# A change to a kernel

A Trainium2 kernel in Tile. Each change is traced through the code before it is run; then its result is given, and at the end why.

## The inputs

From the reference program:

~~~python
D_MODEL = 1024
BATCH = 1
SEQ = 1024
DEPTH = 2
N_META = 16
CHUNK = 64
N_PAD = (-N_META) % CHUNK
DN_HEADS = 4
DN_HEAD_DIM = 128
DN_WIDTH = DN_HEADS * DN_HEAD_DIM
SC_GROUPS = 4
SC_WIDTH = D_MODEL - DN_WIDTH
MIX_WIDTH = DN_WIDTH + SC_WIDTH
DN_CONV = 3
SC_CONV = 3
D_FF = ((-(-8 * D_MODEL // 3) + 255) // 256) * 256
RMS_EPS = 1e-6
L2_EPS = 1e-6
IN_SIZES = (3 * DN_WIDTH, DN_WIDTH, 2 * DN_HEADS, 2 * DN_HEADS, SC_WIDTH, SC_WIDTH, SC_WIDTH)
IN_WIDTH = 4 * DN_WIDTH + 4 * DN_HEADS + 3 * SC_WIDTH
kernel_name = "hymba_gdn_shortconv_encoder"
_drawn_inputs = setup_inputs
def setup_inputs(seed: int = 0) -> dict:
    key = jax.random.key(seed)
    ks = jax.random.split(key, 16)
    f32 = jnp.float32
    x = jax.random.normal(ks[0], (BATCH, SEQ, D_MODEL), f32)
    meta_tokens = jax.random.normal(ks[1], (N_META, D_MODEL), f32)
    norm1_w = 1.0 + 0.01 * jax.random.normal(ks[2], (DEPTH, D_MODEL), f32)
    w_in = jax.random.normal(ks[3], (DEPTH, D_MODEL, IN_WIDTH), f32) * D_MODEL ** -0.5
    conv_qkv_w = jax.random.normal(ks[4], (DEPTH, DN_CONV, 3 * DN_WIDTH), f32) * DN_CONV ** -0.5
    a_log = jnp.log(jax.random.uniform(ks[5], (DEPTH, 2, DN_HEADS), f32, minval=1.0, maxval=16.0))
    dt = jnp.exp(jax.random.uniform(ks[6], (DEPTH, 2, DN_HEADS), f32,
                                    minval=math.log(1e-3), maxval=math.log(1e-1)))
    dt_bias = dt + jnp.log(-jnp.expm1(-dt))
    dn_norm_w = 1.0 + 0.01 * jax.random.normal(ks[7], (DEPTH, DN_HEAD_DIM), f32)
    sc_conv_w = jax.random.normal(ks[8], (DEPTH, SC_CONV, SC_WIDTH), f32) * SC_CONV ** -0.5
    w_out = jax.random.normal(ks[9], (DEPTH, MIX_WIDTH, D_MODEL), f32) * MIX_WIDTH ** -0.5
    norm2_w = 1.0 + 0.01 * jax.random.normal(ks[10], (DEPTH, D_MODEL), f32)
    w_gate_up = jax.random.normal(ks[11], (DEPTH, D_MODEL, 2 * D_FF), f32) * D_MODEL ** -0.5
    w_down = jax.random.normal(ks[12], (DEPTH, D_FF, D_MODEL), f32) * D_FF ** -0.5
    final_norm_w = 1.0 + 0.01 * jax.random.normal(ks[13], (D_MODEL,), f32)
    return {"x": x, "meta_tokens": meta_tokens, "norm1_w": norm1_w, "w_in": w_in,
            "conv_qkv_w": conv_qkv_w, "a_log": a_log, "dt_bias": dt_bias,
            "dn_norm_w": dn_norm_w, "sc_conv_w": sc_conv_w, "w_out": w_out,
            "norm2_w": norm2_w, "w_gate_up": w_gate_up, "w_down": w_down,
            "final_norm_w": final_norm_w}
def setup_inputs(seed=0):
    import zlib
    import numpy as np
    out = dict(_drawn_inputs(seed))
    spreads = {}
    factors = {'meta_tokens': 2.865,
     'norm1_w': 3.116,
     'dn_norm_w': 8.0,
     'norm2_w': 6.153,
     'final_norm_w': 5.486}
    for name, (base, spread) in spreads.items():
        noise = np.random.default_rng([zlib.crc32(name.encode()), seed]).standard_normal(out[name].shape)
        drawn = base * np.exp(spread * noise) if base else spread * noise
        out[name] = __import__('jax').numpy.asarray(drawn.astype(out[name].dtype))
    for name, factor in factors.items():
        out[name] = (out[name] * factor).astype(out[name].dtype)
    return out
~~~

## The kernel

This version passes the check below. Parts that the changes do not touch are left out, as marked.

~~~python
from contextlib import ExitStack
import concourse.bass as bass
import concourse.tile as tile
from concourse import mybir
from concourse._compat import with_exitstack
F32 = mybir.dt.float32
F32R = mybir.dt.float32r
BF16 = mybir.dt.bfloat16
AF = mybir.ActivationFunctionType
ALU = mybir.AluOpType
DEPTH = 2
D = 1024
KT = 8
NMETA = 16
L = 1040
H = 4
HD = 128
FT = 22
# ... lines 19 to 32 left out
def trunk(ctx: ExitStack, tc: tile.TileContext, xT, w_in, w_ba, w_out, w_gu, w_dn,
          par_d, alog_d, dtb_d, cst_d, eye_d, out):
    nc = tc.nc
    sb = ctx.enter_context(tc.tile_pool(name="sb", bufs=1))
    wp = ctx.enter_context(tc.tile_pool(name="wp", bufs=3))
    dram = ctx.enter_context(tc.tile_pool(name="dram", bufs=1, space=bass.MemoryType.DRAM))
    psp = ctx.enter_context(tc.tile_pool(name="psp", bufs=2, space=bass.MemoryType.PSUM))
    cnt = [0]
    def nm(p):
        cnt[0] += 1
        return f"{p}_{cnt[0]}"
    def big(tag, dt=F32):
        return sb.tile([128, 4, L], dt, tag=tag, name=nm(tag))
    def row(tag, dt=F32, bufs=1):
        return sb.tile([128, L], dt, tag=tag, bufs=bufs, name=nm(tag))
    def t2k(tag):
        return sb.tile([128, 4, 128], F32, tag="ck2", bufs=5, name=nm(tag))
    def c4k(tag="c"):
        return sb.tile([128, L], F32, tag="c", bufs=2, name=nm(tag))
    def bank(tag):
        return psp.tile([128, 512], F32, tag=tag, bufs={"acc": 3, "a": 1, "f": 2, "b": 2}[tag], name=nm("p" + tag))
    def pa():
        return bank("a")
# ... lines 56 to 62 left out
    def after(ins, prev):
        if prev is not None:
            tc.add_manual_dep(ins.ins, prev.ins.name, dep, reason="order")
        return ins
    def at_prio(p):
        tc.cur_priority = p
    mm = nc.tensor.matmul
    act = nc.scalar.activation
    tt = nc.vector.tensor_tensor
    stt = nc.vector.scalar_tensor_tensor
    ts = nc.vector.tensor_scalar
    ptt = nc.gpsimd.tensor_tensor
    dma = nc.sync.dma_start
    adma = nc.scalar.dma_start
# ... lines 77 to 98 left out
    def wsplit(src, hi, lo, raw=None):
        kk = src.shape[1]
# ... lines 101 to 105 left out
    def wload(src, nk):
        res = []
        step = min(nk, WK)
        for k0 in range(0, nk, step):
            kk = min(step, nk - k0)
# ... lines 111 to 117 left out
    ends_ = []
    def dense(ws, xs, chunks, evac, pool=None, order=None):
        for (n0, n1) in chunks:
            n = n1 - n0
            ps = (pool or pacc)()
            K = len(xs)
# ... lines 124 to 149 left out
        return stt(out=xl, in0=h, scalar=wcol, in1=xh.bitcast(F32), op0=ALU.mult, op1=ALU.subtract)
    def add_sq(h, ss, first, add=nc.vector.tensor_tensor, dve=False, prev=None):
# ... lines 152 to 168 left out
    def finish_bc(ss, n0, n1, dst, ps=None, r=None):
        e = (n1 - n0) // 4
        sums = ps is None
        ps = bank("a") if sums else ps
# ... lines 173 to 176 left out
        nc.vector.reciprocal(out=r, in_=r)
# ... lines 178 to 182 left out
    S = [(("a0", "a1", "a2"), "a3"), (("b0", "b1", "b2"), "b3")]
    def new_x(tags):
        (t0, t1, t2), r = tags
        A, B, C = big(t0, F32R), big(t1, F32R), big(t2, F32R)
# ... lines 187 to 203 left out
        for m0, m1 in groups:
# ... lines 205 to 223 left out
        return tt(out=sqs[i], in0=hv[m], in1=hv[m], op=ALU.mult)
    def first_sums():
        order = (0, 4, 1, 5, 2, 6, 3, 7)
        for i0 in (0, 2, 4, 6):
            ready = [square(i, order[i]) for i in (i0, i0 + 1)]
            for i in (i0, i0 + 1):
                for j in range(4):
                    one = mm(fps[32 * j:32 * j + 32, 0:260], ones[:, 0:32], sqs[i][:, 260 * j:260 * j + 260], start=(i == 0), stop=(i == KT - 1), skip_group_check=True)
# ... lines 232 to 234 left out
    ident = sb.tile([128, 128], F32, name="ident")
# ... lines 236 to 245 left out
    tt(out=sel2, in0=ident[:, 0:16], in1=ident[:, 32:48], op=ALU.add)
    for j in (2, 3):
        tt(out=sel2, in0=sel2, in1=ident[:, 32 * j:32 * j + 16], op=ALU.add)
# ... lines 249 to 256 left out
    for l in range(DEPTH):
        last = l == DEPTH - 1
        X, Y = S[l % 2], S[1 - l % 2]
# ... lines 260 to 262 left out
        base = tc.cur_priority
# ... lines 264 to 278 left out
        def conv(src, dst, wc, prev=None):
            after(act(out=dst, in_=src, func=AF.Copy, scale=pcol(wc + 1)), prev)
            stt(out=dst[:, 1:L], in0=src[:, 0:L - 1], scalar=pcol(wc), in1=dst[:, 1:L], op0=ALU.mult, op1=ALU.add)
            stt(out=dst[:, 0:L - 1], in0=src[:, 1:L], scalar=pcol(wc + 2), in1=dst[:, 0:L - 1], op0=ALU.mult, op1=ALU.add)
        szd = dram.tile([4, 128, L], F32, name=nm("szd"))
        yd = dram.tile([4, 128, L], F32, name=nm("yd"))
        vkd = dram.tile([9, 128, 2, 512], F32, name=nm("vkd"))
        aqd = dram.tile([9, 2, 128, 512], F32, name=nm("aqd"))
        gd = dram.tile([72, 128], F32, name=nm("gd"))
        rnd = dram.tile([8, L], F32, name=nm("rnd"))
        od = dram.tile([9, 128, 512], F32, name=nm("od"))
        hd = dram.tile([KT, 128, L], F32, name=nm("hd"))
        m0d = dram.tile([2, 2, 4, 16, 16], F32, name=nm("m0d"))
        rsd = [dram.tile([4, 260], F32, name=nm("rsd")) for _ in range(2)]
        off = sb.tile([128, 2, 128], F32, tag="off", name=nm("off"))
        dma(off.rearrange("p a b -> p (a b)"), cst_d[:, C_NF:C_NF + 256])
        gt = big("P0")
# ... lines 296 to 303 left out
        def gate_rows():
            for (n0, n1) in FULL:
                ps = pacc()
                for k in range(KT):
                    j = k % 4
                    mm(ps[32 * j:32 * j + 32, :n1 - n0], wb[:, k, :], hrows[k][:, n0:n1], start=(k < 4), stop=(k > 3), skip_group_check=True)
                act(out=bat[:, n0:n1], in_=ps[:, :n1 - n0], func=AF.Copy)
        def gates():
            tt(out=bat, in0=bat, in1=rstd, op=ALU.mult)
            ps = bank("b")
            for c in range(9):
                s0 = 0 if c == 0 else 16 + 128 * (c - 1)
                mm(ps[:, c * 16:(c + 1) * 16], bat[:, s0:s0 + 128], sel2, start=True, stop=True)
            def small(n):
                return sb.tile([128, 2, 9, 4], F32, tag=n, name=nm(n))
            def fl(t):
                return t.rearrange("p a b c -> p (a b c)")
            g, negG, nGb, negE, gl, bkd = (small(n) for n in ("g", "negG", "nGb", "negE", "gl", "bkd"))
# ... lines 322 to 324 left out
            for d in range(2):
                tt(out=sv[0][:, 36 * d:36 * d + 36].rearrange("p (c h) -> p c h", c=9), in0=psv[:, :, 1, 4 * d:4 * d + 4],
                   in1=dtb[:, l, 4 * d:4 * d + 4].unsqueeze(1).to_broadcast([128, 9, 4]), op=ALU.add)
                ts(out=sv[0][:, 72 + 36 * d:108 + 36 * d].rearrange("p (c h) -> p c h", c=9), in0=psv[:, :, 0, 4 * d:4 * d + 4], scalar1=-1.0, scalar2=None, op0=ALU.mult)
            act(out=sv[1], in_=sv[0], func=AF.Abs)
            act(out=sv[1], in_=sv[1], func=AF.Exp, scale=-1.0)
            ts(out=sv[2], in0=sv[1], scalar1=2.0, scalar2=None, op0=ALU.add)
            nc.vector.reciprocal(out=sv[2], in_=sv[2])
            tt(out=sv[1], in0=sv[1], in1=sv[2], op=ALU.mult)
            tt(out=sv[2], in0=sv[1], in1=sv[1], op=ALU.mult)
            ts(out=sv[3], in0=sv[2], scalar1=1.0 / 17.0, scalar2=None, op0=ALU.mult)
            for q in (15, 13, 11, 9, 7, 5, 3):
                stt(out=sv[3], in0=sv[3], scalar=1.0 / q, in1=sv[2], op0=ALU.add, op1=ALU.mult)
            stt(out=sv[3], in0=sv[3], scalar=1.0, in1=sv[1], op0=ALU.add, op1=ALU.mult)
            ts(out=sv[0], in0=sv[0], scalar1=0.0, scalar2=None, op0=ALU.max)
            stt(out=sv[0], in0=sv[3], scalar=2.0, in1=sv[0], op0=ALU.mult, op1=ALU.add)
            nA = scr[:, 600:608]
            act(out=nA, in_=alog[:, l, :], func=AF.Exp)
            ts(out=nA, in0=nA, scalar1=-1.0, scalar2=None, op0=ALU.mult)
            for d in range(2):
                tt(out=g[:, d], in0=sv[0][:, 36 * d:36 * d + 36].rearrange("p (c h) -> p c h", c=9),
                   in1=nA[:, 4 * d:4 * d + 4].unsqueeze(1).to_broadcast([128, 9, 4]), op=ALU.mult)
                ts(out=g[:, d, 0, :], in0=g[:, d, 0, :], scalar1=mask16, scalar2=None, op0=ALU.mult)
            psG = bank("b")
            for d in range(2):
                mm(psG[:, 36 * d:36 * d + 36], (utri, ltri)[d], fl(g)[:, 36 * d:36 * d + 36], start=True, stop=True)
            mm(psG[:, 72:144], ones, fl(g), start=True, stop=True)
            ts(out=fl(negG), in0=psG[:, 0:72], scalar1=-1.0, scalar2=None, op0=ALU.mult)
            psT = bank("b")
            nc.tensor.transpose(psT[0:72, 0:128], fl(negG), ident)
            grows = gt[0:72, 2, 0:128]
            nc.vector.tensor_copy(grows, psT[0:72, 0:128])
            dma(gd, grows)
            tt(out=fl(nGb), in0=fl(negG), in1=sv[0][:, 72:144], op=ALU.subtract)
            act(out=fl(negE), in_=psG[:, 0:72], func=AF.Exp)
            ts(out=fl(negE), in0=fl(negE), scalar1=-1.0, scalar2=None, op0=ALU.mult)
# ... lines 361 to 366 stand in the diff
        def normalise(dst, l2, r):
            r4 = row(Y[1] + "f")[:, 0:260]
            act(out=r4, in_=l2[:, 0:260], func=AF.Sqrt, scale=1.0, bias=epsc)
            nc.vector.reciprocal(out=r4, in_=r4)
            for h in range(H):
                qdma(rnd[r + h].rearrange("(a c) -> a c", a=4), r4.rearrange("(a b) c -> a b c", b=32)[:, h, :])
            for h in range(H):
                bc = c4k("bc")
                qdma(bc, rnd[r + h].partition_broadcast(128))
                tt(out=dst[:, h, :], in0=dst[:, h, :], in1=bc, op=ALU.mult)
        def k_out(c, prev):
            n = 16 if c == 0 else 128
# ... lines 379 to 394 stand in the diff
        metas = []
        def chunk_g(c):
            if not Pd:
                Pd.extend(sb.tile([128, 4 * L], F32, tag=f"P{d}", name=nm("P")) for d in range(2))
                Pv.extend(p[:, 0:4096].rearrange("p (q i) -> p q i", i=128) for p in Pd)
                p_ = sb.tile([128, 4 * L], F32, tag=Y[0][2], name=nm("ptm"))
                ptm.extend(p_[:, 512 * i:512 * i + 512].rearrange("p (h i) -> p h i", h=4) for i in range(8))
            n, s0 = span(c)
            for d in (dirs0 if c == 0 else (0, 1)):
                gr = ptm[(2 * c + d) % 8]
                adma(gr[0:n, :, 0:n], gd[36 * d + 4 * c:36 * d + 4 * c + 4, 0:n].partition_broadcast(n))
# ... lines 406 to 430 stand in the diff
                            r0, r1, a0, a1 = (0, s, s, 16) if d == 0 else (s + 1, 16, 0, s + 1)
                            sh = [4, r1 - r0, a1 - a0]
# ... lines 433 to 452 stand in the diff
            tile_ = big(Y[0][2]).rearrange("p a b -> p (a b)")
            inv["W"], inv["X"] = tile_[:, 0:2048], tile_[:, 2048:4096]
            W, Xi = (inv[n].rearrange("p (d a b) -> p d a b", d=2, a=32) for n in "WX")
            dg = [c4k("x")[:, 0:1024].rearrange("p (a b) -> p a b", a=32) for _ in range(2)]
            for d in range(2):
                dma(Xi[:, d], eye_d)
                for b in range(4):
                    act(out=dg[d][B[b]], in_=Pv[d][B[b], :, B[b]], func=AF.Copy)
                nc.vector.transpose(out=W[:, d] if d == 0 else W[:, d].rearrange("p r c -> p c r"), in_=dg[d].rearrange("p q i -> p i q"))
        def substitute():
            W, Xi = (inv[n].rearrange("p (d a b) -> p d a b", d=2, a=32) for n in "WX")
            Tm = c4k("Tm")
            for j in range(0, 31):
# ... lines 466 to 468 left out
                tt(out=Xi[:, :, j + 1:32, 0:j + 1], in0=Xi[:, :, j + 1:32, 0:j + 1], in1=t, op=ALU.subtract)
        def invert():
# ... lines 471 to 473 left out
            for d in range(2):
                rows, cols = (Xi[:, d], Xi[:, d].rearrange("p i c -> p c i"))[::1 - 2 * d]
                nc.vector.transpose(out=XB[d].rearrange("p q c -> p c q"), in_=cols)
                nc.vector.transpose(out=ZB[:, d].rearrange("p q i -> p i q"), in_=rows)
                for b in range(4):
                    act(out=Pv[d][B[b], :, B[b]], in_=ZB[B[b], d], func=AF.Copy)
# ... lines 480 to 483 left out
            for d, f, s in (pairs[0], pairs[2]):
                fo, so = 32 * (f % 2), 32 * (s % 2)
                nc.vector.tensor_copy(XF[B[f], :, fo:fo + 32], XB[d][B[f]])
                nc.vector.tensor_copy(XF[B[s], :, so:so + 32], XB[d][B[s]])
                nc.vector.memset(XF[B[f], :, so:so + 32], 0.0)
            halves = [slice(0, 16), slice(16, 32)]
            H64 = [slice(0, 64), slice(64, 128)]
            kw = dict(start=True, stop=True, skip_group_check=True)
            def view(t, c):
                return t.rearrange("p (q c) -> p q c", c=c)
            def first():
                pss = [view(bank("f"), 32) for _ in halves]
                def turn(q):
                    out = []
                    for i in range(2):
                        out += [mm(pss[i][B[s ^ 2 * i], q, :], Pv[d][B[f], 16 * i + q, B[s]], XB[d][B[f], 16 * i + q, :], **kw) for (d, f, s) in pairs]
                    return out
                low(lambda: [turn(q) for q in range(16)][0][0], True)
                act(out=QS[:, halves[0], :], in_=pss[0], func=AF.Copy, scale=-1.0)
                act(out=QS[H64[0], halves[1], :], in_=pss[1][H64[1]], func=AF.Copy, scale=-1.0)
                act(out=QS[H64[1], halves[1], :], in_=pss[1][H64[0]], func=AF.Copy, scale=-1.0)
            def second_third(qs):
                ps2, ps3 = (view(bank(t), 32) for t in "bf")
                def turn(q):
                    out = [mm(ps2[B[f], q - qs.start, :], QS[B[s], q, :], Pv[d][B[s], q, B[s]], **kw) for (d, f, s) in pairs]
                    return out + [mm(ps3[B[s], q - qs.start, :], Pv[d][B[s], q, B[s]], QS[B[s], q, :], **kw) for (d, f, s) in (pairs[0], pairs[2])]
                low(lambda: [turn(q) for q in range(qs.start, qs.stop)][0][0], True)
                for d, f, s in (pairs[0], pairs[2]):
                    fo = 32 * (f % 2)
                    nc.vector.tensor_copy(XF[B[s], qs, fo:fo + 32], ps3[B[s]])
                for i, (d, f, s) in enumerate(pairs):
                    if i % 2:
                        act(out=Pv[d][B[f], qs, B[s]], in_=ps2[B[f]], func=AF.Copy)
                    else:
                        nc.vector.tensor_copy(Pv[d][B[f], qs, B[s]], ps2[B[f]])
            eights = [slice(8 * i, 8 * i + 8) for i in range(4)]
            def fourth():
                pss = [view(bank("fb"[i % 2]), 64) for i in range(4)]
                def turns(i):
                    out = []
                    for q in range(8):
                        for j in (i, i + 1):
                            for d in range(2):
                                F_, S_ = H64[d], H64[1 - d]
                                out.append(mm(pss[j][S_ if j == i else F_, q, :], Pv[d][F_, 8 * j + q, S_], XF[F_, 8 * j + q, :], **kw))
                    return out
                low(lambda: [turns(i) for i in (0, 2)][0][0], True)
                for j in range(4):
                    if j % 2 == 0:
                        act(out=XS[:, eights[j], :], in_=pss[j], func=AF.Copy, scale=-1.0)
                    else:
                        act(out=XS[H64[0], eights[j], :], in_=pss[j][H64[1]], func=AF.Copy, scale=-1.0)
                        ts(out=XS[H64[1], eights[j], :], in0=pss[j][H64[0]], scalar1=-1.0, scalar2=None, op0=ALU.mult)
            def fifth():
                pss = [view(bank("fb"[i % 2]), 64) for i in range(4)]
                def turns(i):
                    out = []
                    for q in range(8):
                        for j in (i, i + 1):
                            for d in range(2):
                                F_, S_ = H64[d], H64[1 - d]
                                out.append(mm(pss[j][F_ if j == i else S_, q, :], XS[S_, 8 * j + q, :], Pv[d][S_, 8 * j + q, S_], **kw))
                    return out
                low(lambda: [turns(i) for i in (0, 2)][0][0], True)
                for j in range(4):
                    for d in range(2):
                        F_, S_ = H64[d], H64[1 - d]
                        to, ps = Pv[d][F_, eights[j], S_], pss[j][F_ if j % 2 == 0 else S_]
                        if d == 0:
                            act(out=to, in_=ps, func=AF.Copy)
                        else:
                            nc.vector.tensor_copy(to, ps)
            return [first, None, lambda: second_third(halves[0]), lambda: second_third(halves[1]), None, fourth, None, fifth]
        l2s = {}
        def sums(which, q, sq_):
            if which not in l2s:
                l2s[which] = bank("f")
            for j, (n0, n1) in enumerate([(260 * j, 260 * j + 260) for j in range(4)]):
                one = mm(l2s[which][32 * j:32 * j + 32, :n1 - n0], sel[:, 3 - q:35 - q], sq_[:, n0:n1], start=(q == 0), stop=(q == 3), skip_group_check=True)
                if j == 0:
                    after(one, last_mm[0])
            if q == 3 and which == "k":
                normalise(KTt, l2s["k"], 4)
            elif q == 3:
                query_lengths(l2s["q"])
        def query_lengths(l2):
            r4 = t2k("r4").rearrange("p a b -> p (a b)")[:, 0:260]
# ... lines 571 to 585 stand in the diff
            act(out=buf, in_=row_, func=AF.Square)
            jobs.append(lambda: sums(which, q, buf))
        seq = (4, 5, 6, 7, 0, 1, 2, 3)
        opened = []
        gate_weights()
        if l > 0:
            gate_rows()
        if l == 0:
            opened = [trow(), trow()]
            ws = [pre.pop(4), pre.pop(5)]
            for n0n1 in FULL:
                for t, w, pool in zip(opened, ws, (None, lambda: bank("f"))):
                    dense(w, x, [n0n1], to_row_late(t), pool)
                    if n0n1[1] == L and pool is None:
                        first_sums()
                        gate_rows()
        for pos, i in enumerate(seq):
            hh = pos % 4
            if pos == 2:
                evp[0] = base - 60000
# ... lines 606 to 614 left out
            dst = (QT if i < 4 else KTt)[:, hh, :]
            if l == 0 and pos == 0:
                pre[seq[2]] = wload(w_in[l, seq[2]], KT)
            conv(t, dst, P_CV + 3 * i, whi_done[0] if l == 0 and pos == 0 else None)
            if i >= 4:
                lengths("k", hh, dst, t)
            if pos == 2:
                g, negG, nGb, negE, gl, bkd = gates()
# ... lines 623 to 628 left out
        for hh in range(4):
            lengths("q", hh, QT[:, hh, :], c4k("sq"))
# ... lines 631 to 635 left out
        mmp[0] = base + 1000000
        def z_tile(m):
            t = trow()
            inproj(12 + m, to_row(t), chunks=ochunks)
            t = t[:, o0:L]
            act(out=t, in_=t, func=AF.Silu)
            ts(out=t, in0=t, scalar1=pcol(P_DN), scalar2=None, op0=ALU.mult)
            dma(szd[m][:, o0:L], t)
        def low(f, hold=False):
            here = tc.cur_priority
            at_prio(mmp[0])
            one = f()
            if hold:
                after(one, last_mm[0])
            mmp[0] = tc.cur_priority
            at_prio(here)
# ... lines 652 to 665 stand in the diff
                    low(lambda: nc.tensor.transpose(ps[:, c * 128:(c + 1) * 128], vt[:, 128 * c:128 * c + 128], ident))
                act(out=vt, in_=ps, func=AF.Copy)
                adma(vkd[c0:c0 + 4, :, 0, i * 128:(i + 1) * 128].rearrange("c p e -> p c e"), vt.rearrange("p (c e) -> p c e", c=4))
        ca = [0, 1, 8, 2, 7, 3, 6, 4, 5]
        for i in range(4):
            t = trow()
            inproj(8 + i, to_row(t))
            v = trow() if i % 2 == 0 else row(Y[1] + "f")
            conv(t, v, P_CV + 3 * (8 + i))
            act(out=v, in_=v, func=AF.Silu)
            jobs.extend([lambda i=i, v=v, c0=c0: v_store(i, v, c0) for c0 in (0, 1, 5)])
        def sc_tile(i):
# ... lines 678 to 697 left out
        for j, q in enumerate((4, 5, 0, 6, 7, 1, 2, 3)):
# ... lines 699 to 710 left out
        top = tc.cur_priority
        rec = sb.tile([128, 4 * L], F32, tag=Y[0][2], name=nm("rec"))
        O = QT
        St = [t2k("S") for _ in range(2)]
        qso = [t2k("qs") for _ in range(2)]
        vvs = [c4k("vv") for _ in range(2)]
        bk = [[bank("f"), bank("f")], [bank("b"), bank("b")]]
        fin = row(Y[1] + "f")
        nfin = [0]
        done = set()
        read = {}
        def v4(t, p=128):
# ... lines 723 to 742 stand in the diff
                opened[0] = ph
            def gm(*args, **kw):
                one = mm(*args, **kw)
                if opened[0] is not None and tied:
                    after(one, ready[1 - d].get(opened[0]) if tied == 1 else ends[1 - d])
                if opened[0] == "A":
                    after(one, behind)
                opened[0] = None
                ends[d] = one
                return one
            vv = vvs[d]
            vn, vs = v4(vv[:, 0:512]), v4(vv[:, 512:1024])
            if first:
                r = V
            else:
                ks = b0
                group("A")
                for h in range(H):
                    gm(ks[0:n, h, :], KTt[:, h, s0:s0 + n], St[d][:, h, :], start=True, stop=True)
# ... lines 762 to 770 stand in the diff
                for h in range(H):
                    act(out=qs[0:n, h, :], in_=b1[0:n, h, :], func=AF.Copy, scale=negE[0:n, d, c, h:h + 1])
            yield
            vr = b1
            group("B")
            for h in range(H):
                gm(vr[0:n, h, :], Zs[h], r[0:n, h, :], start=True, stop=True)
# ... lines 778 to 832 stand in the diff
                act(out=pt[0:n, h, :], in_=o[:, h, :], func=AF.Square, accum_out=st[0:n, h:h + 1])
            stt(out=st[0:n], in0=st[0:n], scalar=1.0 / HD, in1=g[0:n, 0, c, :], op0=ALU.mult, op1=ALU.add)
            act(out=st[0:n], in_=st[0:n], func=AF.Sqrt)
            nc.vector.reciprocal(out=st[0:n], in_=st[0:n])
            tt(out=o, in0=o, in1=st[0:n].unsqueeze(2).to_broadcast([n, 4, 128]), op=ALU.mult)
            for h in range(H):
                nc.tensor.transpose(pt[:, h, 0:n], o[:, h, :], ident[0:n, 0:n])
            tt(out=O[:, :, s0:s0 + n], in0=pt[:, :, 0:n], in1=sz, op=ALU.mult)
# ... lines 841 to 847 stand in the diff
                    at_prio(prios[i])
                    try:
                        next(one)
                    except StopIteration:
                        steps[i] = None
                    prios[i] = tc.cur_priority
                if None in steps:
                    steps = []
        at_prio(top + 300000)
        mmp[0] = base + 2000000
        chunks = ochunks
        hb = [big(X[0][0]), big(X[0][1])]
# ... lines 860 to 863 left out
        for i in range(4):
# ... lines 865 to 867 left out
            yt.append(t)
            ys.append((yh[:, i, :], row(X[1], F32R, 3) if i < 3 else row(X[1] + "f", F32R)))
        for j, (n0, n1) in enumerate(chunks):
            for t, (hi, lo) in zip(yt, ys):
                after(act(out=hi[:, n0:n1], in_=t[:, n0:n1], func=AF.Copy), read.get((1, 2)) if j and not last else None)
                tt(out=lo[:, n0:n1], in0=t[:, n0:n1], in1=hi[:, n0:n1].bitcast(F32), op=ALU.subtract)
        def add_h(m, then=None):
            def f(ps, n0, n1):
                tt(out=hr[m][:, n0:n1], in0=ps, in1=hr[m][:, n0:n1], op=ALU.add)
                if then is not None:
# ... lines 878 to 888 left out
        oh, ol = (sb.tile([128, 4, L], F32R, tag=f"P{d}", name=nm("o")) for d in range(2))
# ... lines 890 to 893 left out
        for (n0, n1) in hcut[0] + hcut[1]:
            for h in range(H):
                act(out=oh[:, h, n0:n1], in_=O[:, h, n0:n1], func=AF.Copy)
                tt(out=ol[:, h, n0:n1], in0=O[:, h, n0:n1], in1=oh[:, h, n0:n1].bitcast(F32), op=ALU.subtract)
        os_ = [(oh[:, h, :], ol[:, h, :]) for h in range(H)]
        def half(ap, z):
            v = ap.rearrange("p (g e) -> p g e", g=4) if len(ap.shape) == 2 else ap.rearrange("p k (g e) -> p k g e", g=4)
            s = slice(1, 3) if z == 0 else slice(0, 4, 3)
            return v[:, s, :] if len(ap.shape) == 2 else v[:, :, s, :]
        at_prio(base + 3000000)
        evp[0], wpr[0] = base + 2100000, base + 2200000
        ss = row("rstd")
        def out_part(z, m):
            dense(wload(w_out[l, m, :, 0:4, :], 4), os_, hcut[z], add_h(m), pwide)
            v, sv = half(hr[m][:, o0:L], z), half(ss[:, o0:L], z)
            if m == 0:
                act(out=sv, in_=v, func=AF.Square)
            else:
                sq = c4k("sq")[:, 0:NB].rearrange("p (g e) -> p g e", g=2)
                act(out=sq, in_=v, func=AF.Square)
# ... lines 914 to 919 left out
        def t_split(T, src, z, k0):
            hi, lo = (t[:, k0:k0 + 2, :].rearrange("p k (g e) -> p k g e", g=2) for t in T)
            s = half(src[:, k0:k0 + 2, o0:L], z)
            act(out=hi, in_=s, func=AF.Copy)
            tt(out=lo, in0=s, in1=hi.bitcast(F32), op=ALU.subtract)
# ... lines 925 to 929 left out
        def t_sum(k, z, src, col, other, op=ALU.subtract):
            stt(out=hx(k, z), in0=src, scalar=col, in1=other, op0=ALU.mult, op1=op)
        ad = dram.tile([FT, 128, L], F32, name=nm("ad"))
        ring = [None]
        wn = [0]
        def wslot(early=False):
            i = 0 if early else wn[0] % 7
            wn[0] += not early
            if i in (0, 2, 4):
                return tuple(wp.tile([128, WK, 128], F32R, tag=t, name=nm(t)) for t in ("whi", "wlo"))
# ... lines 940 to 943 left out
        def w_op(src, early=False):
# ... lines 945 to 954 left out
        CW = E if E * 4 > 1024 else NB
        NJ = NB // CW
        def prod(ps, w, t, j, first, stop=True, prev=None):
            nk = w[0].shape[1]
            for k in range(nk):
                cs = slice(CW * j, CW * j + CW)
                th, tl = (t[0][k], t[1][k]) if isinstance(t[0], list) else (t[0][:, k, :], t[1][:, k, :])
                one = mm(ps[:, :CW], w[0][:, k, :], th[:, cs], start=first and k == 0, stop=False, skip_group_check=True)
# ... lines 963 to 965 left out
                one = mm(ps[:, :CW], w[1][:, k, :], th[:, cs], start=False, stop=stop and k == nk - 1, skip_group_check=True)
# ... lines 967 to 984 left out
        def early_weights(i):
            f, q = EARLY[i]
            A = raw4("raw")
# ... lines 988 to 998 left out
        ts(out=npar, in0=par[:, l * P_L + P_N2:l * P_L + P_N2 + 4], scalar1=-1.0, scalar2=None, op0=ALU.mult)
# ... lines 1000 to 1057 left out
        at, read_out = [0], {}
        def behind(ins):
# ... lines 1060 to 1081 left out
        def s_sum(which, n):
            S = s_raw(n)
# ... lines 1084 to 1087 left out
        def s_under(f):
            adds = []
            for i, n in enumerate({18: range(0, 4), 19: range(4, 8), 20: (8, 9), 21: (10, 11)}.get(f, ())):
                S = s_raw(n)
# ... lines 1092 to 1135 left out
        def b_load(fh, z, i):
            to = b_room()
# ... lines 1138 to 1193 left out
        TB, us, rows, gate = {}, [], [], []
# ... lines 1195 to 1235 left out
        for f in range(FT):
# ... lines 1237 to 1269 left out
            end = f == FT - 1
# ... lines 1271 to 1298 left out
            def block():
                P = [pbank(), ps["c", 1] if NJ == 2 else pbank(), ps["c", 0]]
# ... lines 1301 to 1399 left out
        def last_weights(m):
            if not fin_w:
                fin_w.append(flat(Y[0][2], F32R)[:, 0:4096].rearrange("p (m k e) -> p m k e", m=8, k=4))
                rows = [row(Y[1], F32R, 3) for _ in range(3)] + [row(Y[1] + "f", F32R)]
# ... lines 1404 to 1415 left out
        for u, (p, b, m) in enumerate(UNITS):
# ... lines 1417 to 1432 left out
            for j in range(NJ):
                ps = bks[p == "P2", m, j]
                cs = slice(CW * j, CW * j + CW)
                for k in range(3):
                    th, tl = t_slot(3 * (u // 4) + k)
                    st = p in ("P2", "P5", "P1") and b == 0 and k == 0
                    en = b == NBK - 1 and k == 2
                    one = mm(ps[:, :CW], wh[:, k, :], th[:, cs], start=st, stop=False, skip_group_check=True)
# ... lines 1441 to 1516 left out
        for base in (2576, 3088, 2064):
# ... lines 1518 to 1550 left out
def kernel(**inputs):
# ... lines 1552 to 1557 left out
    for name in _NAMES:
        arrays[f"in_{name}"] = lay[name]
        args.append(nc.dram_tensor(f"in_{name}", lay[name].shape, mybir.dt.from_np(lay[name].dtype), kind="ExternalInput").ap())
    args.append(nc.dram_tensor("out_0", (8, 128, 1024), F32, kind="ExternalOutput").ap())
# ... lines 1562 to 1566 left out
~~~

## The check

Each version is built for the chip and then run in the instruction-level simulator with its race detector on. The run must end, and the outputs must be finite and agree with the reference within bounds. A version can fail by a data race, a semaphore race, a deadlock, NaN or inf, wrong values, a read of memory that it has not written, or a refusal by the build. The simulator fills memory that was never written with NaN and refuses most reads of bytes that still belong to an earlier tile. Tile gives a tile its slot at its first write; tiles of one tag take their slots in the order in which the code first writes them, while other ready work may be reordered; a deadlock over slots is found when the kernel is built.

## Change 1, to the kernel above

~~~diff
--- before.py
+++ after.py
@@ -361,6 +361,9 @@
             tt(out=fl(bkd), in0=psG[:, 72:144], in1=fl(nGb), op=ALU.add)
             act(out=fl(bkd), in_=fl(bkd), func=AF.Exp)
             act(out=fl(gl), in_=psG[:, 72:144], func=AF.Exp)
+            m0_col(0, bkd[:, 0, 0, :])
+            if not last:
+                m0_col(1, negE[:, 1, 0, :])
             return g, negG, nGb, negE, gl, bkd
         kq = {"q": big(Y[0][1]), "k": big(Y[0][0])}
         QT, KTt = kq["q"], kq["k"]
@@ -379,16 +382,28 @@
             s0 = 0 if c == 0 else 16 + 128 * (c - 1)
             ps = pa()
             for h in range(H):
-                after(nc.tensor.transpose(ps[0:n, h * 128:(h + 1) * 128], KTt[:, h, s0:s0 + n], ident), prev if h == 0 else None)
+                after(nc.tensor.transpose(ps[:, h * 128:(h + 1) * 128], KTt[:, h, s0:s0 + 128], ident), prev if h == 0 else None)
+            n = max(n, 32)
             kt = t2k("kt")
             act(out=kt[0:n].rearrange("p a b -> p (a b)"), in_=ps[0:n], func=AF.Copy)
             adma(vkd[c, 0:n, 1, :], kt[0:n].rearrange("p a b -> p (a b)"))
-        at0 = [sb.tile([16, 4, 16], F32, tag=f"at0{d}", name=nm("at0")) for d in range(2)]
-        P0 = [sb.tile([16, 4, 16], F32, tag=f"P0{d}", name=nm("P0")) for d in range(2)]
+        at0 = [sb.tile([128, 32], F32, tag=f"at0{d}", name=nm("at0")) for d in range(2)]
+        Z0 = [sb.tile([128, 32], F32, tag=f"Z0{d}", name=nm("Z0")) for d in range(2)]
+        m0 = sb.tile([128, 3], F32, tag="m0", name=nm("m0"))
+        ex = sb.tile([128, 128], F32, tag="ex", name=nm("ex"))
+        nc.vector.memset(m0, 1.0)
+        for d in range(2):
+            nc.vector.memset(at0[d], 0.0)
+            nc.vector.memset(Z0[d], 0.0)
+        def pack(to, src):
+            for h in range(H):
+                dma(to[32 * h:32 * h + 16, :], src[h])
+        def m0_col(i, src):
+            for h in range(H):
+                act(out=m0[32 * h:32 * h + 16, i:i + 1], in_=src[0:16, h:h + 1], func=AF.Copy)
         dirs0 = [0] if last else [0, 1]
         dtd = dram.tile([9, 2, 128, 512], F32, name=nm("dtd"))
         Pd, Pv = [], []
-        Z0 = P0
         def span(c):
             return (16, 0) if c == 0 else (128, 16 + 128 * (c - 1))
         ptm = []
@@ -406,25 +421,27 @@
                 for h in range(H):
                     stt(out=gr[0:n, h, 0:n], in0=gr[0:n, h, 0:n], scalar=nGb[0:n, d, c, h:h + 1], in1=off[0:n, d, 0:n], op0=ALU.subtract, op1=ALU.add)
                 act(out=gr[0:n, :, 0:n], in_=gr[0:n, :, 0:n], func=AF.Exp, scale=-1.0)
-                adma(dtd[c, d].rearrange("p (h i) -> p h i", h=4)[0:n, :, 0:n], gr[0:n, :, 0:n])
+                if c > 0 or not last:
+                    adma(dtd[c, d].rearrange("p (h i) -> p h i", h=4)[0:n, :, 0:n], gr[0:n, :, 0:n])
         def chunk_p(c):
             n, s0 = span(c)
             kk = bank("b").rearrange("p (h i) -> p h i", h=4)
             for h in range(H):
-                end = mm(kk[0:n, h, 0:n], KTt[:, h, s0:s0 + n], KTt[:, h, s0:s0 + n], start=True, stop=True)
+                end = mm(kk[:, h, 0:n], KTt[:, h, s0:s0 + 128], KTt[:, h, s0:s0 + n], start=True, stop=True)
                 if h == 0:
                     after(end, last_mm[0])
             k_out(c, end)
             for d in (dirs0 if c == 0 else (0, 1)):
                 gr = ptm[(2 * c + d) % 8]
-                dst = P0[d] if c == 0 else Pv[d][:, 4 * c - 4:4 * c, :]
+                P0 = t2k("p0")[0:16, :, 0:16] if c == 0 else None
+                dst = P0 if c == 0 else Pv[d][:, 4 * c - 4:4 * c, :]
                 tt(out=dst, in0=kk[0:n, :, 0:n], in1=gr[0:n, :, 0:n], op=ALU.mult)
                 if c == 0:
+                    dma(m0d[d, 0].rearrange("h j i -> j h i"), P0)
                     def meta(d=d):
                         mt = t2k("mt").rearrange("p a b -> p (a b)")[0:4].rearrange("p (w a b) -> p w a b", w=2, a=16)
                         Wm, Zm = mt[:, 0], mt[:, 1]
                         Tm = t2k("mt").rearrange("p a b -> p (a b)")[0:4, 0:256].rearrange("p (a b) -> p a b", a=16)
-                        dma(m0d[d, 0].rearrange("h j i -> j h i"), P0[d])
                         dma(Wm, m0d[d, 0])
                         dma(Zm, eye_d[0:4, :, :][:, 0:16, 0:16])
                         for s in (range(15, 0, -1) if d == 0 else range(0, 15)):
@@ -433,20 +450,29 @@
                             ptt(out=Tm[:, r0:r1, a0:a1], in0=Wm[:, r0:r1, s:s + 1].to_broadcast(sh), in1=Zm[:, s:s + 1, a0:a1].to_broadcast(sh), op=ALU.mult)
                             ptt(out=Zm[:, r0:r1, a0:a1], in0=Zm[:, r0:r1, a0:a1], in1=Tm[:, r0:r1, a0:a1], op=ALU.subtract)
                         dma(m0d[d, 1], Zm)
-                        dma(P0[d], m0d[d, 1].rearrange("h j i -> j h i"))
+                        pack(Z0[d][:, 0:16], m0d[d, 1])
                     metas.append(meta)
             if c in (0, 5) and metas:
                 metas.pop(0)()
+        def chunk_a0():
+            qk = bank("b")
+            low(lambda: [mm(qk[32 * h:32 * h + 32, 0:16], KTt[:, h, 0:32], QT[:, h, 0:16], start=True, stop=True, skip_group_check=True) for h in range(H)])
+            for d in range(2):
+                dt_ = t2k("dt")[:, 0, 0:16]
+                nc.vector.memset(dt_, 0.0)
+                pack(dt_, dtd[0, d].rearrange("p (h i) -> h p i", h=4)[:, 0:16, 0:16])
+                tt(out=at0[d][:, 0:16], in0=qk[:, 0:16], in1=dt_, op=ALU.mult)
         def chunk_a(c):
+            if c == 0:
+                return None if last else chunk_a0()
             n, s0 = span(c)
             qk = bank("b").rearrange("p (h i) -> p h i", h=4)
             low(lambda: [mm(qk[0:n, h, 0:n], KTt[:, h, s0:s0 + n], QT[:, h, s0:s0 + n], start=True, stop=True) for h in range(H)])
-            for d in (dirs0 if c == 0 else (0, 1)):
+            for d in (0, 1):
                 dt_ = t2k("dt")
                 adma(dt_[0:n, :, 0:n], dtd[c, d].rearrange("p (h i) -> p h i", h=4)[0:n, :, 0:n])
-                tt(out=at0[d] if c == 0 else dt_, in0=qk[0:n, :, 0:n], in1=dt_[0:n, :, 0:n], op=ALU.mult)
-                if c > 0:
-                    dma(aqd[c, d], dt_.rearrange("p a b -> p (a b)"))
+                tt(out=dt_, in0=qk[0:n, :, 0:n], in1=dt_[0:n, :, 0:n], op=ALU.mult)
+                dma(aqd[c, d], dt_.rearrange("p a b -> p (a b)"))
         B = [slice(32 * b, 32 * b + 32) for b in range(4)]
         inv = {}
         def sub_start():
@@ -571,15 +597,17 @@
             nc.vector.tensor_copy(r4, l2[:, 0:260])
             for h in range(H):
                 qdma(rnd[h].rearrange("(a c) -> a c", a=4), r4.rearrange("(a b) c -> a b c", b=32)[:, h, :])
-            rows = t2k("rows").rearrange("p a b -> p (a b)")[0:36, 0:128]
+            rows = t2k("rows").rearrange("p a b -> p (a b)")[:, 0:128]
             nc.gpsimd.memset(rows, 0.0)
             for h in range(H):
                 qdma(rows[9 * h:9 * h + 1, 0:16], rnd[h:h + 1, 0:16])
                 qdma(rows[9 * h + 1:9 * h + 9, :], rnd[h, 16:L].rearrange("(c p) -> c p", p=128))
             def turn():
                 ps = pa()
-                low(lambda: nc.tensor.transpose(ps[:, 0:36], rows, ident[0:36, 0:36]))
+                low(lambda: nc.tensor.transpose(ps[:, 0:128], rows, ident))
                 ts(out=g[:, 0].rearrange("p c h -> p h c"), in0=ps[:, 0:36].rearrange("p (h c) -> p h c", h=4), scalar1=HD * EPS, scalar2=HD * EPS * EPS, op0=ALU.mult, op1=ALU.add)
+                if not last:
+                    m0_col(2, g[:, 0, 0, :])
             jobs.append(turn)
         def lengths(which, q, row_, buf):
             act(out=row_, in_=row_, func=AF.Silu)
@@ -652,14 +680,14 @@
         def v_store(i, v, c0):
             ps = pa()
             if c0 == 0:
-                low(lambda: nc.tensor.transpose(ps[0:16, 0:128], v[:, 0:16], ident))
-                vm = t2k("vm")[0:16, 0, :]
+                low(lambda: nc.tensor.transpose(ps[:, 0:128], v[:, 0:128], ident))
+                vm = t2k("vm")[0:32, 0, :]
                 here = tc.cur_priority
                 at_prio(evp[0])
-                nc.vector.tensor_copy(vm, ps[0:16, 0:128])
+                nc.vector.tensor_copy(vm, ps[0:32, 0:128])
                 evp[0] = tc.cur_priority
                 at_prio(here)
-                dma(vkd[0, 0:16, 0, i * 128:(i + 1) * 128], vm)
+                dma(vkd[0, 0:32, 0, i * 128:(i + 1) * 128], vm)
             else:
                 vt = v[:, 16 + 128 * (c0 - 1):16 + 128 * (c0 + 3)]
                 for c in range(4):
@@ -723,20 +751,15 @@
             return t[0:p].rearrange("p (h e) -> p h e", h=4)
         ready, ends = [{}, {}], [None, None]
         def scan_step(d, c, first, final, tied=False, behind=None):
-            n = 16 if c == 0 else 128
-            s0 = 0 if c == 0 else 16 + 128 * (c - 1)
+            n, s0 = 128, 16 + 128 * (c - 1)
             base = d * 2048
             V, K, A, sz = (rec[:, base + 512 * i:base + 512 * i + 512].rearrange("p (h e) -> p h e", h=4) for i in range(4))
             dma(V[0:n].rearrange("p h e -> p (h e)"), vkd[c, 0:n, 0, :])
             if not final:
                 dma(K[0:n].rearrange("p h e -> p (h e)"), vkd[c, 0:n, 1, :])
-            if c > 0:
-                dma(A.rearrange("p h e -> p (h e)"), aqd[c, d])
-                Zs = [Pv[d][:, (c - 1) * 4 + h, :] for h in range(4)]
-                As = [A[:, h, :] for h in range(4)]
-            else:
-                Zs = [Z0[d][:, h, :] for h in range(4)]
-                As = [at0[d][:, h, :] for h in range(4)]
+            dma(A.rearrange("p h e -> p (h e)"), aqd[c, d])
+            Zs = [Pv[d][:, (c - 1) * 4 + h, :] for h in range(4)]
+            As = [A[:, h, :] for h in range(4)]
             b0, b1 = (v4(t) for t in bk[d])
             opened = [None]
             def group(ph):
@@ -762,9 +785,8 @@
                 r = vn
                 for h in range(H):
                     ready[d]["B"] = stt(out=r[0:n, h, :], in0=ks[0:n, h, :], scalar=negE[0:n, d, c, h:h + 1], in1=V[0:n, h, :], op0=ALU.mult, op1=ALU.add)
-            need_o = not (c == 0 and d == 0)
             qs = None
-            if need_o and not first:
+            if not first:
                 qs = qso[d]
                 for h in range(H):
                     gm(b1[0:n, h, :], QT[:, h, s0:s0 + n], St[d][:, h, :], start=True, stop=True)
@@ -778,55 +800,98 @@
             for h in range(H):
                 if not final:
                     ready[d]["C"] = act(out=vs[0:n, h, :], in_=vr[0:n, h, :], func=AF.Copy, scale=bkd[0:n, d, c, h:h + 1])
-            if need_o:
-                ready[d]["C"] = read[d, c] = act(out=vn[0:n], in_=vr[0:n], func=AF.Copy)
+            ready[d]["C"] = read[d, c] = act(out=vn[0:n], in_=vr[0:n], func=AF.Copy)
             yield
             group("C")
             if not final:
                 su = b0
                 for h in range(H):
                     gm(su[:, h, :], K[0:n, h, :], vs[0:n, h, :], start=True, stop=True)
-            extra = None
-            if c == 0 and d == 1:
-                vr2 = b0
-                for h in range(H):
-                    gm(vr2[0:n, h, :], Z0[0][:, h, :], V[0:n, h, :], start=True, stop=True)
-                extra = v4(vv[:, 512:1024])
-                act(out=extra[0:n], in_=vr2[0:n], func=AF.Copy)
-            if need_o:
-                po = b1
-                for h in range(H):
-                    gm(po[0:n, h, :], As[h], vn[0:n, h, :], start=True, stop=extra is None, skip_group_check=True)
-                    if extra is not None:
-                        gm(po[0:n, h, :], at0[0][:, h, :], extra[0:n, h, :], start=False, stop=True, skip_group_check=True)
+            po = b1
+            for h in range(H):
+                gm(po[0:n, h, :], As[h], vn[0:n, h, :], start=True, stop=True, skip_group_check=True)
             if not final:
                 for h in range(H):
                     if first:
                         ready[d]["A"] = nc.vector.tensor_copy(St[d][:, h, :], su[:, h, :])
                     else:
                         ready[d]["A"] = stt(out=St[d][:, h, :], in0=St[d][:, h, :], scalar=gl[:, d, c, h:h + 1], in1=su[:, h, :], op0=ALU.mult, op1=ALU.add)
-            if need_o:
-                pof = po[0:n].rearrange("p h e -> p (h e)")
-                if c > 0 and c not in done:
-                    done.add(c)
-                    if first:
-                        act(out=vs.rearrange("p h e -> p (h e)"), in_=pof, func=AF.Copy)
-                    else:
-                        tt(out=vs, in0=po, in1=qs, op=ALU.subtract)
-                    dma(od[c], vs.rearrange("p h e -> p (h e)"))
+            pof = po.rearrange("p h e -> p (h e)")
+            if c not in done:
+                done.add(c)
+                if first:
+                    act(out=vs.rearrange("p h e -> p (h e)"), in_=pof, func=AF.Copy)
                 else:
-                    finalize(c, n, s0, pof, qs, sz[:, :, 0:n])
+                    tt(out=vs, in0=po, in1=qs, op=ALU.subtract)
+                dma(od[c], vs.rearrange("p h e -> p (h e)"))
+            else:
+                finalize(c, n, s0, pof, qs, sz)
+        def meta_step(d, tied=False, behind=None):
+            base = d * 2048
+            V, K = (rec[:, base + 512 * i:base + 512 * i + 128] for i in range(2))
+            dma(V, vkd[0, 0:32, 0, :].rearrange("t (h e) -> h t e", h=4))
+            b0, b1 = bk[d]
+            vv = vvs[d]
+            vn, qs = vv[:, 0:128], qso[d].rearrange("p h e -> p (h e)")[:, 0:128]
+            P = [slice(32 * h, 32 * h + 32) for h in range(H)]
+            J = [slice(32 * h, 32 * h + 16) for h in range(H)]
+            def heads(ps, lhs, rhs, ph=None, start=True, stop=True):
+                for h in range(H):
+                    one = mm(ps[P[h], 0:128], lhs(h), rhs(h), start=start, stop=stop, skip_group_check=True)
+                    if h == 0 and ph and tied:
+                        after(one, ready[1 - d].get(ph) if tied == 1 else ends[1 - d])
+                    if h == 0 and ph == "A":
+                        after(one, behind)
+                ends[d] = one
+            if d == 0:
+                dma(K, vkd[0, 0:32, 1, :].rearrange("t (h e) -> h t e", h=4))
+                yield
+                heads(b1, lambda h: Z0[0][J[h], :], lambda h: V[J[h], :], "B")
+                bd = vv[:, 512:1024]
+                nc.vector.memset(bd, 0.0)
+                for h in range(H):
+                    ready[d]["C"] = act(out=bd[P[h], 128 * h:128 * h + 128], in_=b1[P[h], 0:128], func=AF.Copy, scale=m0[P[h], 0:1])
+                if not last:
+                    act(out=ex, in_=b1[:, 0:128], func=AF.Copy)
+                yield
+                one = mm(b0, K, bd, start=True, stop=True)
+                if tied:
+                    after(one, ready[1].get("C") if tied == 1 else ends[1])
+                ends[d] = one
+                ready[d]["A"] = nc.vector.tensor_copy(St[d].rearrange("p h e -> p (h e)"), b0)
+                return
+            heads(b0, lambda h: KTt[:, h, 0:32], lambda h: St[d][:, h, :], "A")
+            ready[d]["B"] = stt(out=vn, in0=b0[:, 0:128], scalar=m0[:, 1:2], in1=V, op0=ALU.mult, op1=ALU.add)
+            heads(b1, lambda h: QT[:, h, 0:32], lambda h: St[d][:, h, :])
+            act(out=qs, in_=b1[:, 0:128], func=AF.Copy, scale=m0[:, 1:2])
+            yield
+            heads(b1, lambda h: Z0[1][J[h], :], lambda h: vn[J[h], :], "B")
+            ready[d]["C"] = read[d, 0] = act(out=vn, in_=b1[:, 0:128], func=AF.Copy)
+            yield
+            heads(b1, lambda h: at0[1][J[h], :], lambda h: vn[J[h], :], "C", True, False)
+            heads(b1, lambda h: at0[0][J[h], :], lambda h: ex[J[h], :], None, False, True)
+            sz = rec[:, base + 1536:base + 2048].rearrange("p (h e) -> p h e", h=4)[:, :, 0:16]
+            dma(sz, szd[:, :, 0:16].rearrange("m p t -> p m t"))
+            o = fin[:, 512 * (nfin[0] % 2):512 * (nfin[0] % 2) + 128]
+            nfin[0] += 1
+            tt(out=o, in0=b1[:, 0:128], in1=qs, op=ALU.subtract)
+            pt = pa()
+            st = sb.tile([128, 4], F32, tag="st", bufs=2, name=nm("st"))[:, 0:1]
+            act(out=pt[:, 0:128], in_=o, func=AF.Square, accum_out=st)
+            stt(out=st, in0=st, scalar=1.0 / HD, in1=m0[:, 2:3], op0=ALU.mult, op1=ALU.add)
+            act(out=st, in_=st, func=AF.Sqrt)
+            nc.vector.reciprocal(out=st, in_=st)
+            ts(out=o, in0=o, scalar1=st, scalar2=None, op0=ALU.mult)
+            nc.tensor.transpose(pt[:, 0:128], o, ident)
+            tt(out=O[:, :, 0:16], in0=pt[:, 0:128].rearrange("p (h t) -> p h t", h=4)[:, :, 0:16], in1=sz, op=ALU.mult)
         def finalize(c, n, s0, pof, qs, sz):
             ob = fin[:, 512 * (nfin[0] % 2):512 * (nfin[0] % 2) + 512]
             nfin[0] += 1
             o = ob[0:n].rearrange("p (h e) -> p h e", h=4)
             dma(sz, szd[:, :, s0:s0 + n].rearrange("m p t -> p m t"))
-            if c > 0:
-                dma(ob[0:n], od[c])
-                tt(out=o, in0=o, in1=qs[0:n], op=ALU.subtract)
-                tt(out=ob[0:n], in0=pof, in1=ob[0:n], op=ALU.add)
-            else:
-                tt(out=ob[0:n], in0=pof, in1=qs[0:n].rearrange("p h e -> p (h e)"), op=ALU.subtract)
+            dma(ob[0:n], od[c])
+            tt(out=o, in0=o, in1=qs[0:n], op=ALU.subtract)
+            tt(out=ob[0:n], in0=pof, in1=ob[0:n], op=ALU.add)
             pt = v4(pa())
             st = sb.tile([128, 4], F32, tag="st", bufs=2, name=nm("st"))
             for h in range(H):
@@ -841,7 +906,10 @@
         nb = 8 if last else 9
         order = [((1, s), (0, s)) if s < nb else ((0, s),) for s in range(9)]
         for group in order:
-            steps = [scan_step(d, s if d == 0 else 8 - s, s == 0, s == (8, nb - 1)[d], len(group) > 1 and 1 + i, ends_[-3] if s == 8 else None) for i, (d, s) in enumerate(group)]
+            steps = []
+            for i, (d, s) in enumerate(group):
+                c, tied, behind = s if d == 0 else 8 - s, len(group) > 1 and 1 + i, ends_[-3] if s == 8 else None
+                steps.append(meta_step(d, tied, behind) if c == 0 else scan_step(d, c, s == 0, s == (8, nb - 1)[d], tied, behind))
             prios = [base - 17000 + 400 * s + 200 * i for i, (d, s) in enumerate(group)]
             while steps:
                 for i, one in enumerate(list(steps)):
~~~

### Trace

1. Hunks in order.
- `gates`: `m0_col` copies `bkd[0:16,0,0,h]` and `negE[0:16,1,0,h]` into `m0[32h:32h+16]`, columns 0 and 1.
- `k_out`: transposes are 128 wide into bank "a"; chunk 0 stores 32 rows to `vkd[0,:,1]`. New tiles: `at0`, `Z0` [128,32], `m0` [128,3], `ex` [128,128], with memsets.
- `chunk_g`, `chunk_p`: the store of `dtd[0]` is skipped when `last`; `kk` gets 128 rows; `P0` moves to tag "ck2"; its DMA to `m0d` moves out of `meta`.
- `meta` packs `m0d[d,1]` into `Z0`; `chunk_a0` is new (bank "b", "ck2").
- `query_lengths`: `rows` is [128,128]; `m0` column 2.
- `v_store`: 32 rows to `vkd[0,:,0]`.
- `scan_step` loses chunk 0; `meta_step` is new (`rec`, `vvs`, `qso`, `bk`, `fin`, "a", "st").
- `finalize` loses its `c == 0` arm; the loop dispatches on `c`.

2. Is `m0` written before it is read? `memset(m0, 1.0)` is traced among the definitions, ahead of the call to `gates()`. Columns 1 and 2 are written when not `last` and read only in the `d == 1` arm. With `nb = 8` the backward direction runs s = 0..7, c = 8..1, so that arm is never reached when `last`. Rows 16..31 of each quadrant hold 1.0. The copies start at partitions 0 and 32h, both reached through dim 0, with SBUF operands on ScalarE. Column 2 is copied right after the `ts` that rewrites `g[:, 0]`, which is the term `finalize` added as `g[0:n, 0, c, :]`.

3. Widened ranges. In `k_out`, c = 0 reads tokens 0:128, c = 4 reads 400:528, c = 8 reads 912:1040, and L = 1040. For c = 0, `n = max(16, 32)` copies `ps[0:32]`, all written by the four transposes. `kk[:, h, 0:16]` is read only at `[0:16]`. `v_store` at c0 = 0 reads `v[:, 0:128]`, whose columns 16 and up are later overwritten through `vt`. The jobs are listed as (0, 1, 5); the lines that pop them are left out. In either order rows 0..15 come from untouched columns, and rows 16..31 are finite. `rows` is memset whole before the 128-wide transpose, and `ps[:, 0:36]` is unchanged.

4. `dtd`, `P0`, `Z0`. `dtd[0]` has one reader, `chunk_a0`, skipped under the same `last` condition as the store. `P0` is written at `[0:16,:,0:16]` and the DMA reads exactly that. The earlier layout gave `Zs[h] = m0d[d,1][h]` as [j,i]; `pack` puts `src[h]` at `Z0[32h+j, i]`, the same matrix, with columns 16..31 zero. In `chunk_a0` four matmuls fill `qk[32h:32h+32, 0:16]`, so all 128 partitions read by the `tt` are written. `dt_` is zeroed and then packed as [p,i], so the rows of keys 16..31 become 0.

5. Can "ck2" (5 slots) lock? Chunk 0 takes `kt`, two `p0`, `mt` and `Tm`: five at most. `kt` and each `p0` are released by a DMA that needs no further slot. Each `dt_` of `chunk_a0` is released by its `tt`. The scan still holds `St` and `qso`, four slots. On tag "c", `vvs[1]` is first written in the second phase of (1,0), and `vvs[0]` by `memset(bd)` just after, the same order as before; the memset waits only on earlier tiles.

6. `meta_step(0)`, s = 0. `V` and `K` land as partition 32h+t, from rows that step 3 shows written. The destination is [128,128] and the source [4,32,128], 16384 elements each, with contiguous rows of 128 and the SBUF side stepping partitions in dim 0 only. How the builder matches unequal ranks is not printed, and the Trainium skill does not say. `heads(b1, Z0[0][J[h]], V[J[h]])` writes 32 rows per head: 16 values, 16 zeros. `bd` is zero outside its diagonal blocks, and block h is scaled by `bkd`. `mm(b0, K, bd)` gives column block h as the sum over t of `K[32h+t]` times `bd[32h+t]`; keys 16..31 meet zeros. The output is 512 fp32 columns, one bank. `ex` keeps `Z0[0]ᵀV`, which the removed `vr2` computed, in its own tile until s = 8.

7. PSUM collisions between row tiles? The Trainium skill, "PSUM — Partial Sum Buffer", states that writes from different row tiles of one tiling mode collide in one bank × quadrant, while different quadrants of a bank ran clean for engine pairs. Here head h uses row tile h and quadrant h, so no quadrant sees two row tiles. The page warns that a second `first_mm` clears an open group in its bank × quadrant. In phase C the four `start=True` matmuls each clear their own quadrant, and the second pass (`at0[0]`, `ex`, `start=False`) adds from the same row tile. Between the full-height pass on `b1` and the tiled pass stands `act(out=qs, in_=b1...)`, which reads the first and precedes the second by a tracked dependency; `act(out=vn...)` does the same between B and C.

8. `meta_step(1)`, s = 8, layer 0. `QT[:, h, 0:32]` now includes tokens 16..31. `O = QT`, and chunk 1 was finalized at s = 7, so those columns hold outputs. They are written and finite, Tile orders the read after that write, and they reach only rows 16..31 of `qs`. Those rows give `o = 0 - qs` and `st = sum/128 + 1.0`, which is positive, so `Sqrt` and the reciprocal stay finite. After the transpose `[:, :, 0:16]` drops them. `vn` rows 16..31 are excluded by `J[h]`. Each VectorE instruction has at most one PSUM tensor input, and its SBUF inputs start at partition 0. `sz` is loaded before its read. The valid rows reproduce `pof - qs` from the removed arm.

9. Generators and manual edges. Both arms of `meta_step` yield twice, as `scan_step` does, so both members of a group end on the third `next`. At s = 0, d = 0 has `tied = 2` and follows `ends[1]`, already traced. At s = 1, `ready[0].get("B")` is None, which `after` skips. At s = 8, d = 1 has `tied = 1` and points at instructions of s = 7. Every edge points backwards. At s = 8 the removed `vr2` matmul carried the phase "C" edge of d = 1; the first `at0[1]` matmul of `heads` carries it now. `finalize` is entered only for a chunk in `done`, never at s = 0, so `qs` is set.

10. Space. `at0` and `P0` took 4 × 256 = 1024 bytes a partition; the new tiles take 4 × 128 + 12 + 512 = 1036 before padding. The total cannot be formed from the printed lines. `ex` is never written when `last`, and a tile with no write takes no slot.

11. Weighing. No step reached a certain fault. The riskiest new access is the tiled accumulation into `b1`, closed by `ps[P[h], 0:128]` paired with `J[h]` in both passes; next is the junk in rows 16..31, closed by the memsets and by `[:, :, 0:16]`. What remains possible is a refusal of the unequal-rank DMA, or of the few added bytes, at build. The version is expected to pass.

Verdict before the run: it passes the check (chance of passing: 77 in 100).

### Result

The version passed the check.

## Why change 1 passed

A near version failed with a data race:

~~~text
PsumBankConflict: PSUM bank conflict (core 0): PE WRITE(pf_451_4213) and the earlier PE WRITE(pf_451_4213) both use PSUM bank 6, partitions 0-31, and nothing orders them: the earlier instruction is PE instruction #2051 and engine PE is only synchronized with PE instructions through #2035. PSUM collision: two Tensor Engine matmuls from different row tiles (stationary operands at SBUF partitions 0 and 32, tiling mode 32x128) write the same PSUM bank quadrant (partitions 0-127 and 0-127) without ordering. The PE array runs different row tiles of one tiling mode concurrently; on trn2 this is NRT error 1004 (PSUM_COLLISION) at 4 or more fp32 columns per matmul and silently wrong sums at 1-2 colum [cut]
~~~

From that version to this one (the hunks that bear on the fault; 3 others are left out):

~~~diff
--- before.py
+++ after.py
@@ -848,12 +848,16 @@
                 yield
                 heads(b1, lambda h: Z0[0][J[h], :], lambda h: V[J[h], :], "B")
-                ready[d]["C"] = act(out=vs, in_=b1[:, 0:128], func=AF.Copy, scale=m0[:, 0:1])
+                bd = vv[:, 512:1024]
+                nc.vector.memset(bd, 0.0)
+                for h in range(H):
+                    ready[d]["C"] = act(out=bd[P[h], 128 * h:128 * h + 128], in_=b1[P[h], 0:128], func=AF.Copy, scale=m0[P[h], 0:1])
+                if not last:
+                    act(out=ex, in_=b1[:, 0:128], func=AF.Copy)
                 yield
-                for h in range(H):
-                    one = mm(su[:, h, :], K[J[h], :], vs[J[h], :], start=True, stop=True)
-                    if h == 0 and tied:
-                        after(one, ready[1].get("C") if tied == 1 else ends[1])
+                one = mm(b0, K, bd, start=True, stop=True)
+                if tied:
+                    after(one, ready[1].get("C") if tied == 1 else ends[1])
                 ends[d] = one
-                ready[d]["A"] = nc.vector.tensor_copy(St[d], su)
+                ready[d]["A"] = nc.vector.tensor_copy(St[d].rearrange("p h e -> p (h e)"), b0)
                 return
             heads(b0, lambda h: KTt[:, h, 0:32], lambda h: St[d][:, h, :], "A")
~~~

The easiest place to break is the state update in the `d == 0` arm of `meta_step`, where the four heads sit at SBUF partitions 0, 32, 64 and 96. The deciding rule comes from the Trainium skill, "PSUM — Partial Sum Buffer": TensorE writes from different row tiles of one tiling mode into one bank × quadrant collide when nothing orders them. The message states the same rule.

The near version ran `mm(su[:, h, :], K[J[h], :], vs[J[h], :], start=True, stop=True)` per head. Each has 16 contraction rows at partition 32h, so its own row tile, and writes all 128 partitions of `b0`. Disjoint columns do not help. The message fits: stationary operands at partitions 0 and 32, tiling mode 32x128, outputs "0-127 and 0-127". It quotes no line, so heads 0 and 1 of this loop are the likely pair.

This version issues one full-height `mm(b0, K, bd, start=True, stop=True)`. `nc.vector.memset(bd, 0.0)` and the writes to `bd[P[h], 128 * h:128 * h + 128]` make `bd` block-diagonal, so column block h collects head h only; rows 16..31 of each head are zero because `Z0` columns 16..31 are. The tiled matmuls left in `heads` pair `J[h]` with `ps[P[h], 0:128]`, one row tile per quadrant. Behaviour on the chip: not run.

The trace in hindsight. The forecast was right. Step 9 is false in two details. The two generators of a group take turns, so at s = 1 the first `next` of d = 0 has already set `ready[0]["B"]` by its `stt` when d = 1 reaches phase B; the value is None at s = 0, not at s = 1. At s = 8 only the "A" edge of d = 1 points at s = 7; its "B" and "C" edges point at instructions of d = 0 at s = 8. All of these are traced earlier, so the conclusion that every edge points backwards stands.

Step 7 decided it with the rule on row tiles per bank × quadrant, and step 6 showed the single `mm(b0, K, bd)` correct. The trace ranked the accumulation into `b1` as riskiest and did not name the full-height form into `b0` as the line that avoids the collision.

Step 3 did not see the lines that pop `jobs` and argued for either order; step 6 rested on unprinted DMA rank matching, step 10 on an unformed space total. The pass settles that the build accepts the [128,128] from [4,32,128] DMA and the added tiles; it settles nothing about the chip.

To carry over. When heads are packed at partitions 32h and used as matmul operands, list for each matmul its stationary start partition and its output partitions: different row tiles of one tiling mode writing one bank × quadrant need ordering, separate banks or quadrants, or one row tile, for instance a single full-height matmul on a block-diagonal operand.
